# A change to a kernel

A Trainium2 kernel in raw Bass. Each change is traced through the code before it is run; then its result is given, and at the end why.

## The inputs

From the reference program:

~~~python
D_MODEL = 1024
BATCH = 1
SEQ = 512
DEPTH = 1
N_META = 16
BLOCK = 128
PAD = BLOCK - N_META
WINDOW = 128
A_HEADS = 8
A_KV_HEADS = 2
A_HEAD_DIM = 64
B_HEADS = 8
B_HEAD_DIM = 64
B_Q_RANK = 256
B_KV_RANK = 128
IDX_HEADS = 4
IDX_DIM = 64
TOPK_MAX = 256
N_BUCKETS = 32
MAX_DISTANCE = 128
TOTAL_HEADS = A_HEADS + B_HEADS
D_FF = -(-8 * D_MODEL // (3 * 256)) * 256
EPS = 1e-6
NEG = -1e30
IN_WIDTHS = (A_HEADS * A_HEAD_DIM, A_KV_HEADS * A_HEAD_DIM, A_KV_HEADS * A_HEAD_DIM,
             B_Q_RANK, B_KV_RANK, IDX_HEADS * IDX_DIM, IDX_DIM, IDX_HEADS, 2 * D_MODEL)
IN_SPLITS = tuple(sum(IN_WIDTHS[:i + 1]) for i in range(len(IN_WIDTHS) - 1))
D_IN = sum(IN_WIDTHS)
HEAD_DIM = 64
A_HEADS_2 = D_MODEL // 256
A_V_DIM = 2 * HEAD_DIM
A_WIDTH = A_HEADS_2 * A_V_DIM
B_HEADS_2 = D_MODEL // 128
B_KV_HEADS = max(1, B_HEADS_2 // 4)
B_GROUP = B_HEADS_2 // B_KV_HEADS
B_WIDTH = B_HEADS_2 * HEAD_DIM
D_FF_2 = -(-8 * D_MODEL // (3 * 256)) * 256
VA_W = A_WIDTH
def setup_inputs(seed=0):
    out = dict(first_inputs(seed))
    for name, value in second_inputs(seed + 1).items():
        if name != "x":
            out[name + "_2"] = value
    return out
def setup_inputs(seed=0):
    import zlib
    import numpy as np
    out = dict(_drawn_inputs(seed))
    spreads = {}
    factors = {'b_gates': 8.0,
     'q_norm_g': 8.0,
     'kv_norm_g': 4.826,
     'idx_k_ln_g': 3.27,
     'idx_k_ln_b': 5.704,
     'sinks': 8.0,
     'norm_mix_2': 3.536,
     'lambda_q1_2': 8.0,
     'lambda_k1_2': 3.091,
     'subln_gain_2': 6.679,
     'sink_logits_2': 64.0,
     'norm_ffn_2': 4.061,
     'norm_final_2': 8.052,
     'lambda_q2_2': 8.0,
     'lambda_k2_2': 8.0}
    for name, (base, spread) in spreads.items():
        noise = np.random.default_rng([zlib.crc32(name.encode()), seed]).standard_normal(out[name].shape)
        drawn = base * np.exp(spread * noise) if base else spread * noise
        out[name] = jnp.asarray(drawn.astype(out[name].dtype))
    for name, factor in factors.items():
        out[name] = (out[name] * factor).astype(out[name].dtype)
    return out
~~~

## The kernel

This version passes the check below. Parts that the changes do not touch are left out, as marked.

~~~python
from contextlib import ExitStack
import numpy as np
import concourse.bass as bass
from concourse import mybir
F32 = mybir.dt.float32
F32R = mybir.dt.float32r
BF16 = mybir.dt.bfloat16
I32 = mybir.dt.int32
ACT = mybir.ActivationFunctionType
ALU = mybir.AluOpType
AX_X = mybir.AxisListType.X
P = 128
D = 1024
KD = D // P
SEQ = 512
NB = SEQ // P
META = 16
NKEY = META + SEQ
MC = NB
# ... lines 20 to 23 left out
HD = 64
NH = 8
# ... lines 26 to 30 left out
QSCALE = HD ** -0.5
LAMBDA0 = 0.8 - 0.6
RSQRT_SEED = float(0x5F3759DF)
NEAR = 2 * P
LEN_A = NEAR + P - 1
LEN_B = NKEY + P - 1
# ... lines 37 to 46 left out
    for length, far in ((LEN_A, P), (LEN_B, 1 << 20)):
# ... lines 48 to 59 left out
PHASES = [("kv1", 4, KD, 1), ("bq1", 2, KD, 1), ("iq1", 2, KD, 1), ("aq1", 4, KD, 2), ("uq1", 4, 2, 1),
# ... lines 61 to 66 left out
PAIRS = {n: s // 2 for n, s, _, _ in PHASES}
# ... lines 68 to 85 left out
class Tally:
    def __init__(self, eng, sem):
        self.eng, self.sem, self.n, self.off = eng, sem, 0, 0
    def link(self, ins):
        ins.then_inc(self.sem, 1)
        self.n += 1
        self.eng.wait_ge(self.sem, self.off + self.n)
# ... lines 93 to 124 left out
        for h in range(NH):
            yield i, h, lo, n * P, w, m, bias, [(lo + c, w + P * c) for c in range(n)]
def two_banks(ap, width):
# ... lines 128 to 138 stand in the diff
        def sem(name):
            return ctx.enter_context(nc.semaphore(name))
        base = -(-nc.sbuf_base // 32) * 32
        top = [base]
        size = {F32: 4, F32R: 4, BF16: 2, I32: 4}
        def at(name, shape, offset, dt=F32):
            n = int(np.prod(shape[1:])) * size[dt]
            assert offset + n <= nc.sbuf_usable_end, (name, offset + n - nc.sbuf_usable_end)
            return nc.alloc_sbuf_tensor_at(name, shape, dt, offset=offset), -(-(offset + n) // 32) * 32
        def keep(name, shape, dt=F32):
            tensor, top[0] = at(name, shape, top[0], dt)
            return tensor
        hT = keep("hT", [P, KD, SEQ])
        stage = keep("stage", [P, 2, NFH * P])
        wh = keep("wh", [P, 2, NFH * P], F32R)
        wl = keep("wl", [P, 2, NFH * P], F32R)
        Rk = keep("Rk", [P, NKEY])
# ... lines 156 to 162 stand in the diff
        g12 = keep("g12", [P, KD])
        kvg = keep("kvg", [P, P])
        ikg = keep("ikg", [P, 2, HD])
        sinkb = keep("sinkb", [P, 2, NH])
        nsink = keep("nsink", [P, 2, NH])
# ... lines 168 to 173 stand in the diff
        iwn = keep("iwn", [P, NB, 4])
        negm = keep("negm", [P, 2 * NB * NH])
        rsum = keep("rsum", [P, 2 * NB * NH])
        st = keep("st", [P, 12, NH])
# ... lines 178 to 192 left out
        hn = keep("hn", [P, 2, KD, NKEY], F32R)
# ... lines 194 to 206 left out
        aqT, o = at("aqT", [P, 4, SEQ], ar0)
        biasA, o = at("biasA", [P, NH, NEAR], o)
        kz, o = at("kz", [P, NH, NKEY], ar0)
        biasB, o = at("biasB", [P, NH, NKEY], o)
        akz, o = at("akz", [P, 2, NKEY], o)
        avn, o = at("avn", [P, NB + 1, P], o)
        cT, o = at("cT", [P, NKEY], o)
# ... lines 214 to 216 left out
        acc, o = at("acc", [P, NB, NKEY], o1)
# ... lines 218 to 223 left out
        bkvT, o = at("bkvT", [P, NKEY], o2)
        ikwT, o = at("ikwT", [P, NKEY], o)
        avT, o = at("avT", [P, NKEY], o)
# ... lines 227 to 233 stand in the diff
        o = max(o, o3)
        causal, o = at("causal", [P, NKEY], o)
        assert o4 <= o
        tail = o
        qT, o = at("qT", [P, 4, SEQ], tail)
        selm, _ = at("selm", [P, NB, NKEY], o, BF16)
        diag, o6 = at("diag", [P, NB, P], o)
        sq, o6 = at("sq", [P, SEQ], o6)
# ... lines 242 to 247 left out
        bqg, o7 = at("bqg", [P, 2, 2, SEQ], o7, F32R)
# ... lines 249 to 276 left out
        psS = ctx.enter_context(nc.psum_tensor("psS", [P, 4, 512], F32))
# ... lines 278 to 283 left out
        psT = ctx.enter_context(nc.psum_tensor("psT", [P, 2, 512], F32))
        def fin_bank(n, half):
            return psS[:, n, :] if half == 0 else (psL[:, 0, :], psL[:, 1, :], psT[:, 0, :], psS[:, 0, :])[n]
        fA_row = nc.dram_tensor("bias_row_A", [NH, LEN_A], F32).ap()
        fB_row = nc.dram_tensor("bias_row_B", [NH, LEN_B], F32).ap()
        fA_dram = nc.dram_tensor("bias_by_distance_A", [P, NH, LEN_A + 1], F32).ap()
        fB_dram = nc.dram_tensor("bias_by_distance_B", [P, NH, LEN_B + 1], F32).ap()
        w_in = [sem(f"w_in{b}") for b in range(2)]
        hi = [sem(f"hi{b}") for b in range(2)]
        lo = [sem(f"lo{b}") for b in range(2)]
        mm = [sem(f"mm{b}") for b in range(2)]
        ev = [sem(f"ev{b}") for b in range(2)]
        x_in = [sem(f"x_in{q}") for q in range(4)]
        dve_own = sem("dve_own")
        pool_own = sem("pool_own")
        meta_in, g1_in, rows_in, tab_in, vec_in, wuk_in, lam_in, lam_sum = [
            sem(n) for n in "meta_in g1_in rows_in tab_in vec_in wuk_in lam_in lam_sum".split()]
        consts, zeros, gvec_t, gvec_ok, x_t, x_taken, xlo, x_sq, meta_sq, meta_ok, meta_t, metaT_ok, mhi, mlo = [
            sem(n) for n in "consts zeros gvec_t gvec_ok x_t x_taken xlo x_sq meta_sq meta_ok meta_t metaT_ok mhi mlo".split()]
        f_mm, fA_ok, f_row, f_out, bias_in = [sem(n) for n in "f_mm fA_ok f_row f_out bias_in".split()]
        diag_ok, bcast, R_ok, ssq_in, ssq_mm = [
            sem(n) for n in "diag_ok bcast R_ok ssq_in ssq_mm".split()]
        nat_t, nat_taken, nat_ok, key_t, key_taken, bqhi, bqlo = [
            sem(n) for n in "nat_t nat_taken nat_ok key_t key_taken bqhi bqlo".split()]
# ... lines 308 to 314 stand in the diff
            ph[n] = {k: sem(f"{n}_{k}") for k in "s neg p pt ptx pv meta es on".split()}
        oT_mm, o_hi, o_lo = [sem(n) for n in "oT_mm o_hi o_lo".split()]
        mix_ok, mix_hi, mix_lo, t_ok, hid_ok, hid_hi, hid_lo = [
            sem(n) for n in "mix_ok mix_hi mix_lo t_ok hid_ok hid_hi hid_lo".split()]
        h_sq, h_sq2, hg_hi, hg_lo = [sem(n) for n in "h_sq h_sq2 hg_hi hg_lo".split()]
        biasD_ok, biasW_ok, dist_ok, df_sum, y_sq, lam_e = [
            sem(n) for n in "biasD_ok biasW_ok dist_ok df_sum y_sq lam_e".split()]
        fin_gain, fin_rms, fin_out = sem("fin_gain"), sem("fin_rms"), sem("fin_out")
        fin_t, fin_ok = [sem("fin_t0"), sem("fin_t1")], [sem("fin_ok0"), sem("fin_ok1")]
# ... lines 324 to 329 left out
        def _(sp):
            def load(name, i, b, src, col, piece=0, width=P):
# ... lines 332 to 335 left out
                sp.dma_start(slot[:, :, piece:piece + width], src[:, :, bass.ds(col, width)]).then_inc(w_in[b], 16)
# ... lines 337 to 343 left out
            for name, n in ROWS[1:]:
                src = t[name].rearrange("a (k p) -> (a k) p", p=P) if len(t[name].shape) == 2 else t[name].rearrange("(k p) -> k p", p=P)
                sp.dma_start(rows[ROW[name]:ROW[name] + n, :], src).then_inc(rows_in, 16)
# ... lines 347 to 401 left out
        @block.gpsimd
        def _(pool):
            own = Tally(pool, pool_own)
# ... lines 405 to 411 stand in the diff
            own.link(pool.affine_select(out=mine8[:], in_=mine8[:], compare_op=ALU.is_ge, fill=0.0, base=META - 1,
                                        pattern=[[META, NH]], channel_multiplier=-1))
            own.link(pool.memset(tab[BUCKETS:BUCKETS + 1, :], NEG))
            own.link(pool.memset(Rk[:, 0:META], 1.0))
            pool.memset(ones[:], 1.0).then_inc(consts, 1)
            for l, name in enumerate(("sinks", "sink_logits_2")):
                src = t[name]
                pool.dma_start(sinkb[:, l, :], bass.AP(tensor=src.tensor, offset=0, ap=[[0, P], [1, NH]])).then_inc(vec_in, 16)
            pool.dma_start(kvg[:], bass.AP(tensor=t["kv_norm_g"].tensor, offset=0, ap=[[0, P], [1, P]])).then_inc(vec_in, 16)
            for n, name in enumerate(("idx_k_ln_g", "idx_k_ln_b")):
# ... lines 422 to 427 stand in the diff
            pool.affine_select(out=causal[:], in_=causal[:], compare_op=ALU.is_ge, fill=NEG, base=NKEY - P,
                               pattern=[[-1, NKEY]], channel_multiplier=1).then_inc(zeros, 1)
            def low(name, i, b):
                pool.wait_ge(hi[b], PAIR0[name] + i + 1)
                n = KC[name] * P
                pool.tensor_tensor(wl[:, b, 0:n], stage[:, b, 0:n], wh[:, b, 0:n].bitcast(F32), ALU.subtract).then_inc(lo[b], 1)
            def low_pair(name, i):
                low(name, i, 0)
                low(name, i, 1)
# ... lines 437 to 465 stand in the diff
                if j >= 3:
                    pool.wait_ge(ph["la"]["neg"], j - 2)
                pool.tensor_tensor(biasM[:, j % 3, 0:K], biasB[:, h, NKEY - K:NKEY], selm[:, i, 0:K], ALU.add).then_inc(biasM_ok, 1)
# ... lines 469 to 475 stand in the diff
            pool.wait_ge(ph["w1"]["neg"], NB * NH)
            for g in range(2):
                other = slice((1 - g) * HD, (2 - g) * HD)
                pool.memset(kz[other, :, :].rearrange("p (c g) k -> p c g k", g=2)[:, :, g, :], 0.0).then_inc(kz_zero, 1)
# ... lines 480 to 493 left out
            def bias_window(h0, h1):
                for h in range(h0, h1):
                    pool.tensor_scalar(biasW[:, h, META:META + WIN2], tmp[:, 0, 0:WIN2],
                                       -(2.0 ** -(h + 1.0)), None, ALU.mult).then_inc(biasW_ok, 1)
# ... lines 498 to 506 stand in the diff
            low_pair("qb2", 0)
            low_pair("qb2", 1)
            bias_block(0)
# ... lines 510 to 521 left out
        def _(act):
# ... lines 523 to 526 left out
            def high(name, i, b):
                act.wait_ge(w_in[b], 16 * (LOAD0[name] + LOADS[name]) + i * (16 * LOADS[name]))
                if not (name == "kv1" and isinstance(i, int) and i == 0):
                    act.wait_ge(mm[b], PAIR0[name] + i)
                n = KC[name] * P
                act.activation(wh[:, b, 0:n], stage[:, b, 0:n], ACT.Copy).then_inc(hi[b], 1)
            def high_next(name, i, last):
                if not last:
                    high(name, i + 1, 0)
                elif AFTER[name]:
                    high(AFTER[name], 0, 0)
            def only_high(name):
                if PAIRS[name] == 2:
                    high(name, 0, 1)
                    high_next(name, 0, False)
                elif PAIRS[name] > 2:
                    with act.Fori(0, PAIRS[name] - 1) as i:
                        high(name, i, 1)
                        high_next(name, i, False)
                high(name, PAIRS[name] - 1, 1)
                high_next(name, PAIRS[name] - 1, True)
            for k in range(KD):
# ... lines 549 to 553 left out
                act.activation(hT[:, k, :], x_bank(k), ACT.Copy).then_inc(x_taken, 1)
# ... lines 555 to 563 left out
            act.activation(hn[:, 0, :, 0:META], metaT[:, 0, :, :], ACT.Copy).then_inc(mhi, 1)
# ... lines 565 to 571 left out
                act.activation(junk[:], xin[:, n, :], ACT.Square, accum_out=st[:, 0, n:n + 1]).then_inc(x_sq, 1)
            high("kv1", 1, 0)
            act.wait_ge(lam_sum, 1)
# ... lines 575 to 602 stand in the diff
                        if step % 2 == 0:
                            high(f"gates{l}", step // 2, 1)
                        else:
                            high_next(f"gates{l}", step // 2, step == 2 * KD - 1)
# ... lines 607 to 620 left out
            def take_turn(p, n, width, dst):
# ... lines 622 to 624 left out
                act.activation(dst[:, n % 2, 0:width], psT[:, n % 2, 0:width], ACT.Copy).then_inc(p["ptx"], 1)
            def heads_high(m, dst, gain=1.0, before={}):
                for i in range(NB):
# ... lines 628 to 630 left out
                    act.activation(dst[:, 0, :, i * P:(i + 1) * P], psS[:, i, :].rearrange("p (c q) -> p c q", c=4),
                                   ACT.Copy, scale=gain).then_inc(o_hi, 1)
# ... lines 633 to 643 left out
            def odd_keys(c):
                act.wait_ge(kz_mm, c + 1)
                act.activation(as_halves(kz[HD:P, 2 * c + 1, :], NKEY), kz_banks(c)[HD:P, :, 0:NKEY // 2], ACT.Copy).then_inc(kz_odd, 1)
# ... lines 647 to 649 left out
            for c in (1, 3):
                act.wait_ge(vB_mm, c + 1)
                act.activation(vB[:, c, :], vB_bank(c), ACT.Copy).then_inc(vB_a, 1)
# ... lines 653 to 660 left out
            def branches(l):
                name, m0 = f"br{l}", (l - 1) * KD
                def pair(i, last):
# ... lines 664 to 667 left out
                    act.activation(mix[:, 0, bass.ds(i, 1), :], mix32[:, 2, :], ACT.Copy).then_inc(mix_hi, 1)
# ... lines 669 to 793 left out
        def _(v):
# ... lines 795 to 797 left out
            def low(name, i, b):
                if name in POOL_LOW:
                    return
                v.wait_ge(hi[b], PAIR0[name] + i + 1)
                n = KC[name] * P
                v.tensor_tensor(wl[:, b, 0:n], stage[:, b, 0:n], wh[:, b, 0:n].bitcast(F32), ALU.subtract).then_inc(lo[b], 1)
            def low_next(name, i, last):
                if not last:
                    low(name, i + 1, 0)
                elif AFTER[name]:
                    low(AFTER[name], 0, 0)
# ... lines 809 to 830 left out
            def x_low(k):
                g = ROW["attn_norm_g"] + k
                v.wait_ge(x_taken, k + 1)
                v.scalar_tensor_tensor(out=hn[:, 1, k, META:], in0=hT[:, k, :], scalar=gvec[:, g:g + 1],
                                       in1=hn[:, 0, k, META:].bitcast(F32), op0=ALU.mult, op1=ALU.subtract).then_inc(xlo, 1)
            v.wait_ge(gvec_t, 1)
            v.tensor_copy(gvec[:, 0:KD], psT[:, 1, 0:KD]).then_inc(gvec_ok, 1)
            v.wait_ge(gvec_ok, 1)
            def meta_low(count):
                v.wait_ge(mhi, count)
                v.tensor_tensor(hn[:, 1, :, 0:META], metaT[:, count - 1, :, :], hn[:, 0, :, 0:META].bitcast(F32), ALU.subtract).then_inc(mlo, 1)
# ... lines 842 to 853 left out
            v.tensor_copy(gvec[:, KD:], psT[:, 1, KD:NROWS]).then_inc(gvec_ok, 1)
# ... lines 855 to 878 left out
            v.wait_ge(consts, 1)
# ... lines 880 to 882 left out
            v.tensor_copy(R, psT[:, 1, :]).then_inc(R_ok, 1)
            v.wait_ge(R_ok, 1)
            def start_rest():
# ... lines 886 to 891 left out
                v.wait_ge(f_mm, 1)
                v.tensor_copy(fA[:], psL[0:NH, 0, 0:LEN_A]).then_inc(fA_ok, 1)
                v.wait_ge(f_mm, 2)
                v.tensor_copy(fB[:, 0:512], psL[0:NH, 1, :])
                v.tensor_copy(fB[:, 512:LEN_B], psT[0:NH, 0, 0:LEN_B - 512]).then_inc(fA_ok, 1)
# ... lines 897 to 899 left out
            def take_keys(name, i, b, dst):
                done(name, i, b)
                v.tensor_tensor(as_halves(dst, NKEY), psS[:, 2 * b:2 * b + 2, 0:NKEY // 2], as_halves(Rk[:], NKEY), ALU.mult).then_inc(ev[b], 1)
            def take_scaled(name, i, b, dst, by, scale=1.0):
                done(name, i, b)
                v.scalar_tensor_tensor(out=dst, in0=psL[:, b, :], scalar=scale, in1=by, op0=ALU.mult, op1=ALU.mult).then_inc(ev[b], 1)
            def split_keys(name, i, b, dst, again=0):
# ... lines 907 to 914 stand in the diff
                ins.then_inc(ev[b], 1)
            keys = [bkvT[:], ikwT[:], None, avT[:]]
            for i in range(2):
# ... lines 918 to 931 left out
            v.wait_ge(ev[0], PAIR0["bq1"] + 1)
            v.wait_ge(ev[1], PAIR0["bq1"] + 1)
            dv.link(v.tensor_tensor(sq[:], bqT[:, 0, :], bqT[:, 0, :], ALU.mult))
            dv.link(v.tensor_tensor(tmp[:, 0, :], bqT[:, 1, :], bqT[:, 1, :], ALU.mult))
            v.tensor_tensor(sq[:], sq[:], tmp[:, 0, :], ALU.add).then_inc(ssq_in, 1)
            v.wait_ge(zeros, 1)
            v.wait_ge(nat_t, 1)
            for n, dst in enumerate((cn, ikn, avn)):
                dv.link(v.tensor_copy(dst[:, 0:NB, :], psS[:, n, :].rearrange("p (c f) -> p c f", c=NB)))
# ... lines 941 to 952 stand in the diff
            dv.link(v.tensor_tensor(t5, cn[:], cn[:], ALU.mult))
            dv.link(v.tensor_reduce(st[:, 6, 0:NC], t5, AX_X, ALU.add))
            dv.link(v.tensor_scalar(st[:, 7, 0:NC], st[:, 6, 0:NC], 1.0 / P, EPS, ALU.mult, ALU.add))
            rsqrt(st[:, 7, 0:NC], rs[:, 0:NC], NC)
# ... lines 957 to 965 stand in the diff
            dv.link(v.tensor_reduce(st[:, 6, 0:NC], ik, AX_X, ALU.add))
            dv.link(v.tensor_scalar(st[:, 7, 0:NC], st[:, 6, 0:NC], 1.0 / HD, None, ALU.mult))
            dv.link(v.tensor_tensor(ikx[:], ik, spread(st[:, 7, 0:NC], HD), ALU.subtract))
            dv.link(v.tensor_tensor(t5, ikx[:], ikx[:], ALU.mult))
            dv.link(v.tensor_reduce(st[:, 6, 0:NC], t5, AX_X, ALU.add))
            dv.link(v.tensor_scalar(st[:, 7, 0:NC], st[:, 6, 0:NC], 1.0 / HD, EPS, ALU.mult, ALU.add))
            rsqrt(st[:, 7, 0:NC], rs[:, 0:NC], NC)
            dv.link(v.tensor_tensor(ikx[:], ikx[:], spread(rs[:, 0:NC], HD), ALU.mult))
            dv.link(v.tensor_tensor(ikx[:], ikx[:], ikg[:, 0, :].unsqueeze(1).broadcast_to([P, NC, HD]), ALU.mult))
# ... lines 975 to 1017 stand in the diff
                    if GATE_DONE[l][step] == j - 1:
                        name, (i, b) = f"gates{l}", divmod(step, 2)
# ... lines 1020 to 1022 left out
                        v.tensor_tensor(tmp[:, b, :], psL[:, b, :], R, ALU.mult).then_inc(ev[b], 1)
            best = st[:, 9, :]
            ROUNDS = TOPK // 8
            def top_rounds(j):
                blk, n = divmod(j, ROUNDS // 2)
                K = META + P * (blk + 1)
# ... lines 1029 to 1031 left out
                if n == ROUNDS // 2 - 1:
                    v.tensor_scalar(selm[:, blk, 0:K], acc[:, blk, 0:K], TAKEN / 2, NEG, ALU.is_gt, ALU.mult).then_inc(sel_ok, 1)
# ... lines 1034 to 1036 left out
            def sink_sum(p, l, i):
                v.wait_ge(p["neg"], NH * (i + 1))
                v.tensor_tensor(st[:, 2, :], sinkb[:, l, :], negm[:, i * NH:(i + 1) * NH], ALU.add).then_inc(p["es"], 1)
            def sink_normed(p, i, dst, turns):
# ... lines 1041 to 1044 left out
                v.tensor_tensor(dst[:, i, :].rearrange("p (h d) -> p h d", h=NH), psS[:, 2 * (i % 2) + 1, :].rearrange("p (h d) -> p h d", h=NH),
                                spread(st[:, 5, :], HD), ALU.mult).then_inc(p["on"], 1)
            def heads_low(m, dst, gain=1.0, before=None):
                for i in range(NB):
                    if before:
                        before(i)
                    v.wait_ge(o_hi, NB * m + i + 1)
                    c = slice(i * P, (i + 1) * P)
# ... lines 1053 to 1059 stand in the diff
                if j < len(units):
                    i, h, _, W, _ = units[j]
                    v.wait_ge(p["s"], j + 1)
# ... lines 1063 to 1071 left out
            def even_keys(c):
                v.wait_ge(kz_mm, c + 1)
                v.tensor_copy(as_halves(kz[0:HD, 2 * c, :], NKEY), kz_banks(c)[0:HD, :, 0:NKEY // 2]).then_inc(kz_even, 1)
# ... lines 1075 to 1082 left out
            v.tensor_tensor(vM[:].rearrange("p (h d) -> p h d", h=NH), vB_bank(NB).rearrange("p (h d) -> p h d", h=NH),
                            spread(mine8[:], HD), ALU.mult).then_inc(vB_d, 1)
            def stack_meta(p, u, cols, dst):
# ... lines 1086 to 1089 left out
                v.tensor_copy(dst[:, i % 2, h * META:(h + 1) * META], cols).then_inc(p["meta"], 1)
            units = list(latent_units())
            p = ph["la"]
            for j in range(len(units) + 5):
                if j < len(units):
                    i, h, K, _ = units[j]
# ... lines 1096 to 1104 left out
                if j >= NH + 4 and (j - 4) % NH == 0:
# ... lines 1106 to 1108 left out
                    v.tensor_tensor(on[:, i, :].rearrange("p (h d) -> p h d", h=NH), psL[:, i % 2, :].rearrange("p (h d) -> p h d", h=NH),
                                    spread(st[:, 5, :], HD), ALU.mult).then_inc(p["on"], 1)
            heads_low(1, oB)
            def branches(l):
                name, m0 = f"br{l}", (l - 1) * KD
                def pair(i, last):
                    low(name, i, 1)
                    done(name, i, 0)
                    v.scalar_tensor_tensor(out=mix32[:, 0, :], in0=gate[:, bass.ds(i, 1), :], scalar=1.0, in1=psL[:, 0, :],
                                           op0=ALU.add, op1=ALU.mult).then_inc(ev[0], 1)
                    low_next(name, i, last)
                    done(name, i, 1)
                    v.scalar_tensor_tensor(out=mix32[:, 1, :], in0=gate[:, bass.ds(i + KD, 1), :], scalar=1.0, in1=psL[:, 1, :],
                                           op0=ALU.add, op1=ALU.mult).then_inc(ev[1], 1)
                    for b in range(2):
                        v.wait_ge(ev[b], PAIR0[name] + i + 1)
                    v.tensor_tensor(mix32[:, 2, :], mix32[:, 0, :], mix32[:, 1, :], ALU.add).then_inc(mix_ok, 1)
# ... lines 1126 to 1363 left out
        def _(pe):
            def product(name, i, b, x, meta=0, made=None, between={}):
                pe.wait_ge(lo[b], PAIR0[name] + i + 1)
                if not (name == "kv1" and isinstance(i, int) and i == 0):
                    pe.wait_ge(ev[b], PAIR0[name] + i)
                kc = KC[name]
                parts = [(psL[:, b, :], META, NKEY)] if x is hn else [(psL[:, b, :], 0, SEQ)]
                if meta:
                    half = NKEY // 2
                    parts = [(psS[:, 2 * b + 1, 0:half], half, NKEY), (psS[:, 2 * b, 0:half], 0, half)]
                for m, (dst, c0, c1) in enumerate(parts):
                    if m and meta > 1:
                        pe.wait_ge(mlo, meta - 1)
                    for k in range(kc):
                        if (m, k) in between:
                            between[m, k]()
                        if made and m == 0:
                            pe.wait_ge(made[0], made[1] + k + 1)
                        for n, (w, part) in enumerate(((wh, 0), (wh, 1), (wl, 0))):
                            ins = pe.matmul(dst, w[:, b, k * P:(k + 1) * P], x[:, part, k, c0:c1], start=k + n == 0, stop=k == kc - 1 and n == 2)
                ins.then_inc(mm[b], 1)
            def products(name, x, first=0, meta=0, made=None):
                if made:
                    product(name, first, 0, x, made=made)
                    product(name, first, 1, x)
                    first += 1
                if PAIRS[name] - first > 2:
                    with pe.Fori(first, PAIRS[name]) as i:
                        for b in range(2):
                            product(name, i, b, x, meta=meta)
                else:
                    for i in range(first, PAIRS[name]):
                        for b in range(2):
                            product(name, i, b, x, meta=meta)
# ... lines 1398 to 1403 left out
            pe.wait_ge(consts, 1)
            pe.wait_ge(g1_in, 16)
            pe.transpose(psT[:, 1, 0:KD], rows[0:KD, :], ident[0:KD, 0:KD]).then_inc(gvec_t, 1)
            def meta_columns():
# ... lines 1408 to 1415 left out
                pe.transpose(psT[:, 1, 0:NROWS], rows[:], ident[0:NROWS, 0:NROWS]).then_inc(gvec_t, 1)
# ... lines 1417 to 1430 left out
            pe.matmul(psL[0:NH, 0, 0:LEN_A], tab[:, 0:NH], hotA[:], start=True, stop=True).then_inc(f_mm, 1)
            pe.matmul(psL[0:NH, 1, :], tab[:, NH:2 * NH], hotB[:, 0:512], start=True, stop=True)
            pe.matmul(psT[0:NH, 0, 0:LEN_B - 512], tab[:, NH:2 * NH], hotB[:, 512:LEN_B], start=True, stop=True).then_inc(f_mm, 1)
            products("kv1", hn, first=1, meta=1)
            pe.wait_ge(fA_ok, 2)
# ... lines 1436 to 1438 left out
            for n, src in enumerate((bkvT, ikwT, avT)):
                for c in range(NB):
                    pe.transpose(psS[:, n, c * P:(c + 1) * P], src[:, META + c * P:META + (c + 1) * P], ident[:])
                ins = pe.transpose(psT[0:META, 0, n * P:(n + 1) * P], src[:, 0:META], ident[:])
            ins.then_inc(nat_t, 1)
            products("iq1", hn)
# ... lines 1445 to 1451 stand in the diff
                for c in range(NB):
# ... lines 1453 to 1480 stand in the diff
                    if k0 == 0:
                        pe.wait_ge(lo[b], PAIR0[name] + i + 1)
                        pe.wait_ge(ev[b], PAIR0[name] + i)
# ... lines 1484 to 1494 left out
            def heads_out(m, src, normed=None, counts=(), before=None):
                for i in range(NB):
# ... lines 1497 to 1499 left out
                        pe.wait_ge(normed, counts[i])
                    if m == 3:
                        pe.wait_ge(o_lo, 2 * NB + i + 1)
# ... lines 1503 to 1508 stand in the diff
            for j in range(len(units) + 3):
                if j < len(units):
                    i, h, k0, W, _ = units[j]
                    if j >= 2:
                        pe.wait_ge(p["neg"], j - 1)
                    pe.matmul(psS[:, 2 * (j % 2), 0:W], aqT[:, h % 4, i * P:(i + 1) * P], akz[:, h // 4, k0:k0 + W], start=True, stop=True).then_inc(p["s"], 1)
# ... lines 1515 to 1542 left out
            def head_values(c):
                if c == NB:
                    pe.wait_ge(cm8_ok, 1)
# ... lines 1546 to 1560 left out
            pe.wait_ge(sel_ok, NB)
# ... lines 1562 to 1564 left out
            for j in range(len(units) + 4):
                if j < len(units):
                    i, h, K, _ = units[j]
# ... lines 1568 to 1638 left out
            product("kv2", 0, 0, hn, meta=3, made=(hg_lo, KD), between={(1, 2): sums_of_both})
            product("kv2", 0, 1, hn, meta=1, between={(1, 1): spread_both})
            products("kv2", hn, first=1, meta=1)
# ... lines 1642 to 1648 stand in the diff
                ins = pe.transpose(psT[:, 0, h * P:(h + 1) * P], vm8[:, h].rearrange("p h m -> p (h m)"), ident[:])
# ... lines 1650 to 1655 stand in the diff
            pe.transpose(psT[:, 1, 0:P], vm8[:, 4].rearrange("p h m -> p (h m)"), ident[:]).then_inc(nat_t, 1)
            products("qa2", hn, first=1)
            products("qb2", hn)
# ... lines 1659 to 1662 left out
            for j in range(16 + 4):
                if j < 16:
                    i, h = divmod(j, 4)
                    for m in range(2):
# ... lines 1667 to 1672 left out
                        pe.matmul(psS[:, 2 * m + 1, 0:NKEY // 2], q, kaT[r, h, NKEY // 2:NKEY], start=True, stop=True).then_inc(p["s"], 1)
# ... lines 1674 to 1694 left out
            for j in range(len(units) + 4):
# ... lines 1696 to 1720 left out
                for n, u, i in turns_at(j - 3):
                    pe.wait_ge(p["ptx"], n + 1)
                    if u is None:
                        pe.matmul(psS[:, 2 * (i % 2) + 1, :], PTb[:, n % 2, 0:P], vbM[:], start=False, stop=True, skip_group_check=True).then_inc(p["pv"], 1)
# ... lines 1725 to 1772 left out
~~~

## The check

Each version is built for the chip and then run in the instruction-level simulator with its race detector on. The run must end, and the outputs must be finite and agree with the reference within bounds. A version can fail by a data race, a semaphore race, a deadlock, NaN or inf, wrong values, a read of memory that it has not written, or a refusal by the build. The simulator fills memory that was never written with NaN and refuses most reads of bytes that still belong to an earlier tile.

## Change 1, to the kernel above

~~~diff
--- before.py
+++ after.py
@@ -128,11 +128,11 @@
     return ap[:, :, 0:width // 2] if width > 512 else ap[:, 0, 0:width]
 def as_halves(ap, width):
     return ap.rearrange("p (a b) -> p a b", a=2) if width > 512 else ap
-GATE_QUARTERS = {1: [1] * 6 + [2] * 29, 2: [4] + [2] * 24 + [1] * 10 + [2]}
+GATE_QUARTERS = {1: [5] + [1] * 7 + [2] * 26, 2: [4] + [2] * 24 + [1] * 10 + [2]}
 GATE_START = {l: [n for n, c in enumerate(q) for _ in range(c)][0::4] for l, q in GATE_QUARTERS.items()}
 GATE_DONE = {l: [n for n, c in enumerate(q) for _ in range(c)][3::4] for l, q in GATE_QUARTERS.items()}
 assert all(sum(q) == 4 * 2 * KD for q in GATE_QUARTERS.values())
-UQ_AFTER = {3: (0, 1), 7: (1, 0), 11: (1, 1)}
+GATE_EARLY = 4
 Y_NORM = [8, 10, 12, 14]
 def build(nc, t, out):
     with ExitStack() as ctx:
@@ -156,7 +156,6 @@
         R = Rk[:, META:NKEY]
         tmp = keep("tmp", [P, 2, SEQ])
         ident = keep("ident", [P, P])
-        identb = keep("identb", [P, P], BF16)
         ones = keep("ones", [P, P])
         gvec = keep("gvec", [P, NROWS])
         bhalf = keep("bhalf", [P, 2 * KD])
@@ -168,6 +167,7 @@
         tab = keep("tab", [BUCKETS + 1, 2 * NH])
         wuv = keep("wuv", [P, NH * HD])
         wuk = keep("wuk", [P, NH * HD])
+        ikz = keep("ikz", [P, 2, NKEY])
         cm8 = keep("cm8", [P, NH, META])
         mine8 = keep("mine8", [P, NH])
         metaT = keep("metaT", [P, 2, KD, META])
@@ -227,7 +227,6 @@
         ikn, o = at("ikn", [P, NB + 1, P], o)
         ikx, o = at("ikx", [P, NB + 1, HD], o)
         iqT, o3 = at("iqT", [P, 2, SEQ], o2)
-        ikz, o3 = at("ikz", [P, 2, NKEY], o3)
         relu, o3 = at("relu", [P, 2, NKEY], o3)
         on, o4 = at("on", [P, NB, SEQ], o2)
         PTa, o4 = at("PTa", [P, 2, NEAR], o4)
@@ -308,7 +307,7 @@
         kz_mm, kz_even, kz_odd, kz_zero, vB_mm, vB_a, vB_d, cm8_ok, biasM_ok, vm8_ok = [
             sem(n) for n in "kz_mm kz_even kz_odd kz_zero vB_mm vB_a vB_d cm8_ok biasM_ok vm8_ok".split()]
         lg_mm, lg_taken, lg_used = [sem(n) for n in "lg_mm lg_taken lg_used".split()]
-        sel_ok = sem("sel_ok")
+        sel_ok, keys_zero = sem("sel_ok"), sem("keys_zero")
         th_ok = [sem(f"th_ok{b}") for b in range(2)]
         ph = {}
         for n in ("w1", "la", "df", "w2"):
@@ -405,7 +404,6 @@
             own.link(pool.memset(ident[:], 0.0))
             own.link(pool.affine_select(out=ident[:], in_=ident[:], compare_op=ALU.not_equal, fill=1.0, base=0,
                                         pattern=[[-1, P]], channel_multiplier=1))
-            own.link(pool.tensor_copy(identb[:], ident[:]))
             own.link(pool.memset(mine8[:], 1.0))
             own.link(pool.affine_select(out=mine8[:], in_=mine8[:], compare_op=ALU.is_ge, fill=0.0, base=0,
                                         pattern=[[-META, NH]], channel_multiplier=1))
@@ -422,6 +420,13 @@
                 pool.dma_start(ikg[:, n, :], bass.AP(tensor=t[name].tensor, offset=0, ap=[[0, P], [1, HD]])).then_inc(vec_in, 16)
             for n, name in enumerate(("lambda_q1_2", "lambda_k1_2", "lambda_q2_2", "lambda_k2_2")):
                 pool.dma_start(lam4[:, n, :], bass.AP(tensor=t[name].tensor, offset=0, ap=[[0, P], [1, HD]])).then_inc(lam_in, 16)
+            pool.wait_ge(consts, 1)
+            zeroed = 0
+            for tile_ in (akz, ikz):
+                for g in range(2):
+                    pool.memset(tile_[(1 - g) * HD:(2 - g) * HD, g, :], 0.0).then_inc(keys_zero, 1)
+                    zeroed += 1
+                    pool.wait_ge(keys_zero, zeroed)
             for tile_ in (cn, ikn, avn):
                 pool.memset(tile_[:, MC, :], 0.0)
             own.link(pool.memset(causal[:], 0.0))
@@ -437,29 +442,33 @@
             def lows(name):
                 with pool.Fori(0, PAIRS[name]) as i:
                     low_pair(name, i)
-            def copies(row, dram, length):
-                pool.dma_start(dram[:, :, 0:length], row.unsqueeze(0).broadcast_to([P, NH, length])).then_inc(f_out, 16)
-            def windows(dram, length, tile_, width):
+            def copies(row, dram, length, h0, h1):
+                pool.dma_start(dram[:, h0:h1, 0:length], row[h0:h1].unsqueeze(0).broadcast_to([P, h1 - h0, length])).then_inc(f_out, 16)
+            def windows(dram, length, tile_, width, h0, h1):
                 pitch = NH * (length + 1)
-                src = bass.AP(tensor=dram.tensor, offset=P - 1, ap=[[pitch - 1, P], [length + 1, NH], [1, width]])
-                pool.dma_start(tile_[:], src).then_inc(bias_in, 16)
+                src = bass.AP(tensor=dram.tensor, offset=P - 1 + h0 * (length + 1), ap=[[pitch - 1, P], [length + 1, h1 - h0], [1, width]])
+                pool.dma_start(tile_[:, h0:h1, :], src).then_inc(bias_in, 16)
             pool.wait_ge(fA_ok, 2)
             pool.dma_start(fA_row[:], fA[:]).then_inc(f_row, 16)
             pool.dma_start(fB_row[:], fB[:]).then_inc(f_row, 16)
             pool.wait_ge(f_row, 2 * 16)
-            copies(fA_row, fA_dram, LEN_A)
-            copies(fB_row, fB_dram, LEN_B)
+            copies(fA_row, fA_dram, LEN_A, 0, NH)
             low_pair("iq1", 0)
-            pool.wait_ge(f_out, 2 * 16)
-            windows(fA_dram, LEN_A, biasA, NEAR)
+            pool.wait_ge(f_out, 16)
+            windows(fA_dram, LEN_A, biasA, NEAR, 0, NH)
             low_pair("aq1", 0)
-            windows(fB_dram, LEN_B, biasB, NKEY)
             low_pair("aq1", 1)
+            pool.wait_ge(key_taken, 2)
+            pool.tensor_copy(cm8[:], cT[:, 0:META].unsqueeze(1).broadcast_to([P, NH, META])).then_inc(cm8_ok, 1)
             low_pair("uq1", 0)
             low_pair("uq1", 1)
-            pool.wait_ge(key_taken, 1)
-            pool.tensor_copy(cm8[:], cT[:, 0:META].unsqueeze(1).broadcast_to([P, NH, META])).then_inc(cm8_ok, 1)
-            lows("gates1")
+            for i in range(PAIRS["gates1"]):
+                if 1 <= i < 5:
+                    copies(fB_row, fB_dram, LEN_B, 2 * i - 2, 2 * i)
+                if 2 <= i < 6:
+                    pool.wait_ge(f_out, 16 * i)
+                    windows(fB_dram, LEN_B, biasB, NKEY, 2 * i - 4, 2 * i - 2)
+                low_pair("gates1", i)
             def mask_bias(j):
                 i, h, K, _ = la_units[j]
                 pool.wait_ge(sel_ok, i + 1)
@@ -469,7 +478,7 @@
             la_units = list(latent_units())
             for b in range(2):
                 pool.wait_ge(mm[b], PAIR0["br1"])
-            pool.wait_ge(bias_in, 2 * 16)
+            pool.wait_ge(bias_in, 5 * 16)
             for j in range(3):
                 mask_bias(j)
             pool.wait_ge(biasM_ok, 3)
@@ -498,9 +507,9 @@
             for b in range(2):
                 pool.wait_ge(ev[b], PAIR0["kv2"] + 4)
             pool.tensor_copy(vm8[:, 0:4], vaT[:, :, 0:META].unsqueeze(2).broadcast_to([P, 4, NH, META])).then_inc(vm8_ok, 1)
+            low_pair("qa2", 0)
             pool.wait_ge(ev[1], PAIR0["kv2"] + 5)
             pool.tensor_copy(vm8[:, 4], vbT[:, 0:META].unsqueeze(1).broadcast_to([P, NH, META])).then_inc(vm8_ok, 1)
-            low_pair("qa2", 0)
             low_pair("qa2", 1)
             pool.wait_ge(dist_ok, 2)
             pool.memset(biasD[:, :, 0:META], 0.0)
@@ -575,28 +584,41 @@
             act.activation(lam[:, 2:4], lam[:, 0:2], ACT.Exp).then_inc(lam_e, 1)
             high("kv1", 1, 1)
             high_next("kv1", 1, True)
-            for name in ("bq1", "iq1", "aq1"):
-                only_high(name)
+            only_high("bq1")
+            high("iq1", 0, 1)
             act.wait_ge(ssq_in, 1)
             for k in range(2):
                 g = ROW["q_norm_g"] + k
                 act.activation(bqg[:, 0, k, :], bqT[:, k, :], ACT.Copy, scale=gvec[:, g:g + 1]).then_inc(bqhi, 1)
+            for i in range(2):
+                high("aq1", 0, i)
+            high("aq1", 1, 0)
+            act.wait_ge(key_t, 1)
+            act.activation(cT[:, META:NKEY], psS[:, 0, :], ACT.Copy)
+            act.activation(cT[:, 0:META], psT[:, 0, 0:META], ACT.Copy).then_inc(key_taken, 1)
+            def relu_of(u0, u1):
+                for u in range(u0, u1):
+                    K = META + P * (u // 4 + 1)
+                    act.wait_ge(lg_mm, u + 1)
+                    if u >= 2:
+                        act.wait_ge(lg_used, u - 1)
+                    src = psS[:, 2 * (u % 2):2 * (u % 2) + 2, :]
+                    if K > 512:
+                        act.activation(relu[:, u % 2, :].rearrange("p (a b) -> p a b", a=2), src[:, :, 0:K // 2], ACT.Relu).then_inc(lg_taken, 1)
+                    else:
+                        act.activation(relu[:, u % 2, 0:K], src[:, 0, 0:K], ACT.Relu).then_inc(lg_taken, 1)
+            high("aq1", 1, 1)
+            relu_of(0, 4)
+            high("uq1", 0, 0)
+            relu_of(4, 8)
             high("uq1", 0, 1)
+            relu_of(8, 9)
             high("uq1", 1, 0)
-            for u in range(4 * NB):
-                K = META + P * (u // 4 + 1)
-                act.wait_ge(lg_mm, u + 1)
-                if u >= 2:
-                    act.wait_ge(lg_used, u - 1)
-                src = psS[:, 2 * (u % 2):2 * (u % 2) + 2, :]
-                if K > 512:
-                    act.activation(relu[:, u % 2, :].rearrange("p (a b) -> p a b", a=2), src[:, :, 0:K // 2], ACT.Relu).then_inc(lg_taken, 1)
-                else:
-                    act.activation(relu[:, u % 2, 0:K], src[:, 0, 0:K], ACT.Relu).then_inc(lg_taken, 1)
-                if u == 5:
-                    high("uq1", 1, 1)
-                if u == 9:
-                    high_next("uq1", 1, True)
+            relu_of(9, 10)
+            high("uq1", 1, 1)
+            relu_of(10, 11)
+            high("gates1", 0, 0)
+            relu_of(11, 16)
             def gate_high(l, j):
                 for step in range(2 * KD):
                     if GATE_START[l][step] == j:
@@ -907,8 +929,8 @@
                 done(name, i, b)
                 for g in range(2):
                     mine, other = slice(g * HD, (g + 1) * HD), slice((1 - g) * HD, (2 - g) * HD)
-                    v.memset(dst[other, g, :], 0.0)
                     if again:
+                        v.memset(dst[other, g, :], 0.0)
                         v.tensor_copy(dst[mine, g, NKEY:NKEY + again], psS[mine, 2 * b, 0:again])
                     ins = v.tensor_tensor(as_halves(dst[mine, g, 0:NKEY], NKEY), psS[mine, 2 * b:2 * b + 2, 0:NKEY // 2],
                                           as_halves(Rk[mine, :], NKEY), ALU.mult)
@@ -941,12 +963,6 @@
                 ins = v.tensor_copy(dst[0:META, MC, :], psT[0:META, 0, n * P:(n + 1) * P])
             ins.then_inc(nat_taken, 1)
             v.wait_ge(nat_taken, 1)
-            low("iq1", 0, 1)
-            take_scaled("iq1", 0, 0, iqT[:, 0, :], R)
-            low_next("iq1", 0, True)
-            take_scaled("iq1", 0, 1, iqT[:, 1, :], R)
-            low("aq1", 0, 1)
-            take_scaled("aq1", 0, 0, aqT[:, 0, :], R, QSCALE)
             NC = NB + 1
             flat = tmp[:, :, :].rearrange("p a n -> p (a n)")
             t5 = flat[:, 0:NC * P].rearrange("p (c f) -> p c f", c=NC)
@@ -957,9 +973,7 @@
             dv.link(v.tensor_tensor(cn[:], cn[:], spread(rs[:, 0:NC], P), ALU.mult))
             v.wait_ge(vec_in, 80)
             v.tensor_tensor(cn[:], cn[:], kvg[:].unsqueeze(1).broadcast_to([P, NC, P]), ALU.mult).then_inc(nat_ok, 1)
-            low_next("aq1", 0, False)
-            take_scaled("aq1", 0, 1, aqT[:, 1, :], R, QSCALE)
-            low("aq1", 1, 1)
+            take_scaled("iq1", 0, 0, iqT[:, 0, :], R)
             t5 = flat[:, 0:NC * HD].rearrange("p (c f) -> p c f", c=NC)
             ik = ikn[:, :, 0:HD]
             dv.link(v.tensor_scalar(iwn[:], ikn[:, 0:NB, HD:HD + 4], (4 * HD) ** -0.5, None, ALU.mult))
@@ -975,43 +989,49 @@
             for c in range(2):
                 ins = v.tensor_tensor(ikn[:, :, c * HD:(c + 1) * HD], ikx[:], ikg[:, 1, :].unsqueeze(1).broadcast_to([P, NC, HD]), ALU.add)
             ins.then_inc(nat_ok, 1)
-            take_scaled("aq1", 1, 0, aqT[:, 2, :], R, QSCALE)
-            low_next("aq1", 1, True)
+            take_scaled("iq1", 0, 1, iqT[:, 1, :], R)
             v.wait_ge(ssq_mm, 1)
             dv.link(v.tensor_scalar(st[:, 7, 0:4], psT[:, 1, 0:4], 1.0 / 256, EPS, ALU.mult, ALU.add))
             rsqrt(st[:, 7, 0:4], rs[:, 0:4], 4)
             diagonals(diag, rs[:, 0:4]).then_inc(diag_ok, 1)
+            take_scaled("aq1", 0, 0, aqT[:, 0, :], R, QSCALE)
+            v.wait_ge(key_t, 1)
+            for g in range(2):
+                mine = slice(g * HD, (g + 1) * HD)
+                v.tensor_copy(ikz[mine, g, META:NKEY], psS[mine, 1, :])
+                ins = v.tensor_copy(ikz[mine, g, 0:META], psT[mine, 0, META:2 * META])
+            ins.then_inc(key_taken, 1)
             v.wait_ge(bqhi, 2)
             for k in range(2):
                 g = ROW["q_norm_g"] + k
                 v.scalar_tensor_tensor(out=bqg[:, 1, k, :], in0=bqT[:, k, :], scalar=gvec[:, g:g + 1], in1=bqg[:, 0, k, :].bitcast(F32),
                                        op0=ALU.mult, op1=ALU.subtract).then_inc(bqlo, 1)
-            take_scaled("aq1", 1, 1, aqT[:, 3, :], R, QSCALE)
-            low("uq1", 0, 1)
-            v.wait_ge(key_t, 1)
-            v.tensor_copy(cT[:, META:NKEY], psS[:, 0, :])
-            v.tensor_copy(cT[:, 0:META], psT[:, 0, 0:META])
-            for g in range(2):
-                mine, other = slice(g * HD, (g + 1) * HD), slice((1 - g) * HD, (2 - g) * HD)
-                v.memset(ikz[other, g, :], 0.0)
-                v.tensor_copy(ikz[mine, g, META:NKEY], psS[mine, 1, :])
-                ins = v.tensor_copy(ikz[mine, g, 0:META], psT[mine, 0, META:2 * META])
-            ins.then_inc(key_taken, 1)
+            take_scaled("aq1", 0, 1, aqT[:, 1, :], R, QSCALE)
             v.wait_ge(bcast, 2)
             v.tensor_copy(sq[:], psT[:, 1, :]).then_inc(R_ok, 1)
             v.wait_ge(R_ok, 2)
+            v.wait_ge(bqlo, 2)
+            def add_logits(u0, u1):
+                for u in range(u0, u1):
+                    i, h = divmod(u, 4)
+                    K = META + P * (i + 1)
+                    v.wait_ge(lg_taken, u + 1)
+                    if h:
+                        v.wait_ge(lg_used, u)
+                    v.scalar_tensor_tensor(out=acc[:, i, 0:K], in0=relu[:, u % 2, 0:K], scalar=iwn[:, i, h:h + 1],
+                                           in1=acc[:, i, 0:K] if h else causal[:, NKEY - K:NKEY], op0=ALU.mult, op1=ALU.add).then_inc(lg_used, 1)
+            add_logits(0, 4)
+            take_scaled("aq1", 1, 0, aqT[:, 2, :], R, QSCALE)
+            add_logits(4, 8)
+            take_scaled("aq1", 1, 1, aqT[:, 3, :], R, QSCALE)
             take_scaled("uq1", 0, 0, qT[:, 0, :], sq[:], QSCALE)
-            for u in range(4 * NB):
-                i, h = divmod(u, 4)
-                K = META + P * (i + 1)
-                v.wait_ge(lg_taken, u + 1)
-                if h:
-                    v.wait_ge(lg_used, u)
-                v.scalar_tensor_tensor(out=acc[:, i, 0:K], in0=relu[:, u % 2, 0:K], scalar=iwn[:, i, h:h + 1],
-                                       in1=acc[:, i, 0:K] if h else causal[:, NKEY - K:NKEY], op0=ALU.mult, op1=ALU.add).then_inc(lg_used, 1)
-                if u in UQ_AFTER:
-                    n, b = UQ_AFTER[u]
-                    take_scaled("uq1", n, b, qT[:, 2 * n + b, :], sq[:], QSCALE)
+            add_logits(8, 9)
+            take_scaled("uq1", 0, 1, qT[:, 1, :], sq[:], QSCALE)
+            add_logits(9, 11)
+            take_scaled("uq1", 1, 0, qT[:, 2, :], sq[:], QSCALE)
+            add_logits(11, 12)
+            take_scaled("uq1", 1, 1, qT[:, 3, :], sq[:], QSCALE)
+            add_logits(12, 16)
             v.wait_ge(lg_used, 4 * NB)
             def gate_part(l, j):
                 for step in range(2 * KD):
@@ -1053,7 +1073,7 @@
                     v.scalar_tensor_tensor(out=dst[:, 1, :, c], in0=psS[:, i, :].rearrange("p (c q) -> p c q", c=4), scalar=gain,
                                            in1=dst[:, 0, :, c].bitcast(F32), op0=ALU.mult, op1=ALU.subtract).then_inc(o_lo, 1)
             dv.link(v.tensor_scalar(nsink[:], sinkb[:], -1.0, None, ALU.mult))
-            v.wait_ge(bias_in, 2 * 16)
+            v.wait_ge(bias_in, 16)
             units = list(window1_units())
             p = ph["w1"]
             for j in range(len(units) + 4):
@@ -1445,7 +1465,7 @@
             pe.wait_ge(ssq_in, 1)
             pe.wait_ge(R_ok, 1)
             sums(sq, 0).then_inc(ssq_mm, 1)
-            products("aq1", hn)
+            product("aq1", 0, 0, hn)
             pe.wait_ge(nat_ok, 2)
             pe.wait_ge(nat_taken, 1)
             for n, src in enumerate((cn, ikn)):
@@ -1453,28 +1473,43 @@
                     pe.transpose(psS[:, n, c * P:(c + 1) * P], src[:, c, :], ident[:])
                 ins = pe.transpose(psT[:, 0, n * META:(n + 1) * META], src[0:META, MC, :], ident[0:META, 0:META])
             ins.then_inc(key_t, 1)
+            product("aq1", 0, 1, hn)
             pe.wait_ge(diag_ok, 2)
             spread_rms(1, diag).then_inc(bcast, 1)
+            def logits(u):
+                def unit():
+                    i, h = divmod(u, 4)
+                    K = META + P * (i + 1)
+                    if u == 0:
+                        pe.wait_ge(key_taken, 2)
+                        pe.wait_ge(keys_zero, 4)
+                    if u >= 2:
+                        pe.wait_ge(lg_taken, u - 1)
+                    q = iqT[:, h // 2, i * P:(i + 1) * P]
+                    if K > 512:
+                        pe.matmul(psS[:, 2 * (u % 2), 0:K // 2], q, ikz[:, h % 2, 0:K // 2], start=True, stop=True)
+                        ins = pe.matmul(psS[:, 2 * (u % 2) + 1, 0:K // 2], q, ikz[:, h % 2, K // 2:K], start=True, stop=True)
+                    else:
+                        ins = pe.matmul(psS[:, 2 * (u % 2), 0:K], q, ikz[:, h % 2, 0:K], start=True, stop=True)
+                    ins.then_inc(lg_mm, 1)
+                return unit
+            product("aq1", 1, 0, hn, between={(0, 4 + n): logits(n) for n in range(4)})
+            product("aq1", 1, 1, hn, between={(0, 1 + 2 * n): logits(4 + n) for n in range(4)})
             pe.wait_ge(bqlo, 2)
             product("uq1", 0, 0, bqg)
-            pe.wait_ge(key_taken, 1)
-            for u in range(4 * NB):
-                i, h = divmod(u, 4)
-                K = META + P * (i + 1)
-                if u >= 2:
-                    pe.wait_ge(lg_taken, u - 1)
-                q = iqT[:, h // 2, i * P:(i + 1) * P]
-                if K > 512:
-                    pe.matmul(psS[:, 2 * (u % 2), 0:K // 2], q, ikz[:, h % 2, 0:K // 2], start=True, stop=True)
-                    ins = pe.matmul(psS[:, 2 * (u % 2) + 1, 0:K // 2], q, ikz[:, h % 2, K // 2:K], start=True, stop=True)
-                else:
-                    ins = pe.matmul(psS[:, 2 * (u % 2), 0:K], q, ikz[:, h % 2, 0:K], start=True, stop=True)
-                ins.then_inc(lg_mm, 1)
-                if u in UQ_AFTER:
-                    product("uq1", *UQ_AFTER[u], bqg)
+            logits(8)()
+            product("uq1", 0, 1, bqg)
+            logits(9)()
+            product("uq1", 1, 0, bqg)
+            logits(10)()
+            logits(11)()
+            product("uq1", 1, 1, bqg)
+            logits(12)()
+            logits(13)()
             def gate_quarters(l, j, part):
                 name, before, count = f"gates{l}", sum(GATE_QUARTERS[l][:j]), (GATE_QUARTERS[l] + [0, 0])[j]
                 mine = range(before, before + count - count // 2) if part == 0 else range(before + count - count // 2, before + count)
+                mine = [quarter for quarter in mine if l == 2 or quarter >= GATE_EARLY]
                 for quarter in mine:
                     i, b = divmod(quarter // 4, 2)
                     k0 = quarter % 4 * (KD // 4)
@@ -1503,6 +1538,7 @@
                     for c in range(4):
                         ins = pe.transpose(psS[:, i, c * P:(c + 1) * P], src[:, i, c * P:(c + 1) * P], ident[:])
                     ins.then_inc(oT_mm, 1)
+            product("gates1", 0, 0, hn, between={(0, 2): logits(14), (0, 5): logits(15)})
             pe.wait_ge(lg_taken, 4 * NB)
             units = list(window1_units())
             p = ph["w1"]
@@ -1642,7 +1678,7 @@
             product("qa2", 0, 0, hn)
             for b in range(2):
                 pe.wait_ge(ev[b], PAIR0["qa2"])
-            pe.wait_ge(vm8_ok, 2)
+            pe.wait_ge(vm8_ok, 1)
             for h in range(4):
                 for c in range(NB):
                     pe.transpose(psS[:, h, c * P:(c + 1) * P], vaT[:, h, META + c * P:META + (c + 1) * P], ident[:])
@@ -1650,6 +1686,7 @@
             ins.then_inc(nat_t, 1)
             product("qa2", 0, 1, hn)
             pe.wait_ge(nat_taken, 2)
+            pe.wait_ge(vm8_ok, 2)
             pe.wait_ge(R_ok, 4)
             for c in range(NB):
                 pe.transpose(psS[:, 0, c * P:(c + 1) * P], vbT[:, META + c * P:META + (c + 1) * P], ident[:])
~~~

### Trace

1. Inventory, in diff order.
- `GATE_QUARTERS[1]` is reshaped, `UQ_AFTER` goes, and `GATE_EARLY` is new.
- `identb` goes. `ikz` moves from the arena to `keep`, so `relu`, `causal` and `tail` shift.
- New semaphore `keys_zero`. Pool zeroes the unused halves of `akz` and `ikz`.
- Pool splits `copies`/`windows` by heads. Bias B is made inside the `gates1` loop, with new counts on `f_out` and `bias_in`.
- `cm8` waits `key_taken` 2, and `vm8` is split around `low_pair("qa2", 0)`.
- ACT gets a new order of `high`, `cT` copies out of PSUM, and `relu_of`.
- DVE: fewer memsets, moved `take_scaled`, and `add_logits`.
- PE: `logits` inside products, and an early `gates1` product.

2. Gate schedule. 5 + 7 + 52 = 64 = 4·2·8, so the assert holds. The list has 34 entries and the `[0, 0]` tail allows index 35, while w1 on PE reaches j = 34. Quarters 0..3 are skipped through `quarter >= GATE_EARLY` and supplied by `product("gates1", 0, 0, ...)`. Trip 0 then holds only quarter 4, which is pair (0, 1). `GATE_DONE` for step 0 is 0, so DVE takes it at j = 1, after that product. The counts agree.

3. Arena. From o2, `bkvT`, `ikwT` and `avT` end at 6336, `ikn` at 8896, `ikx` at 10176. `iqT` ends at 4096, and `relu` now covers 4096..8320. Does `relu` destroy live `ikn`? `iwn` is taken from `ikn` by DVE before `nat_ok` 2. The transposes of `ikn` precede every `logits` on PE, and ACT writes `relu` only after `lg_mm`. Ordered.

4. `o = max(o, o3)` is now 10176, so `causal` begins there. `PTa` ends at 8192 + 2048 = 10240, and 64 bytes overlap. `assert o4 <= o` runs after `causal` is placed (12288), so it holds. DVE's shown reads of `causal` are in `add_logits`, and DVE passes `v.wait_ge(lg_used, 4 * NB)` before the w1 units that lead to `PTa`. Closed for the printed lines. What lies early under `akz` is left out, and so is the full space total; growth is about 4224 - 256 - 2368 = 1600 bytes.

5. Zeroes. For g = 0 Pool clears partitions 64..127 and DVE writes 0..63; for g = 1 the reverse. PE holds `pe.wait_ge(keys_zero, 4)` at u = 0 before reading `ikz`, and w1 reads `akz` later on PE. The `again` path keeps its memset. No NaN arises here.

6. Is there a cycle between ACT, PE, DVE and Pool?
- `aq1` (0,0) needs `ev[0]` from `iq1` (0,0), which now comes before `nat_ok` 2. Then come `key_t`, `aq1` (0,1) and `bcast` 2.
- u = 0 needs `key_taken` 2, given by ACT and DVE after `key_t`. u = 2 needs `lg_taken` 1.
- ACT's relu 2 needs `lg_used` 1. DVE gets there after `aq1` (0,1), `bcast` and `bqlo`, all available.
- Pool's `cm8` follows `low_pair("aq1", 1)`. Its hi[1] comes from `high("aq1", 1, 1)`, before `relu_of(0, 4)`.

7. Middle and end. `high("uq1", 0, 1)` waits for `aq1` (1,1), whose last embedded logit 7 wants `lg_taken` 6; relu 5 has `lg_used` 4. Logit 9 wants 8 and relu 7 precedes it. `high("uq1", 1, 1)` precedes relu 10. `high("gates1", 0, 0)` precedes relu 11, and logits 14 and 15 want 13 and 14, which `relu_of(11, 16)` supplies. No cycle.

8. Key evacuation. ACT reads `psT[:, 0, 0:META]` and DVE reads `psT[mine, 0, META:2 * META]`, both gated only by `key_t`. They use the same bank and the same quadrants, and nothing orders them. The Trainium skill's PSUM page counts reads against reads of one bank × quadrant as a collision. This is a real chip hazard. Whether the check treats two reads as a race is not shown. The printed `kz` copies share banks but use disjoint quadrants. The point stays open.

9. Bias B on Pool, by hand. Before the loop `f_out` = 16, and it is waited in full.
- i = 1: `copies` heads 0:2, no wait.
- i = 2: `copies` heads 2:4, then `pool.wait_ge(f_out, 16 * i)` = 32, then `windows` reads heads 0:2.

Increments issued by then total 16 + 16 + 16 = 48. Does the value 32 prove that heads 0:2 landed? Between the two copies Pool runs only `low_pair("gates1", 1)`, which waits on `hi`. Nothing waits for the first copy.

10. Each of these Pool DMAs raises its semaphore by sixteen separate engine completions. The Trainium skill's DMA page says that two DMAs in flight on one semaphore let a wait pass before the earlier has fully landed, and that sharing a queue gives no completion order. So 32 can be met by, say, 12 increments of the first copy and 4 of the second. The same holds at i = 3 (issued 64, wait 48) and i = 4 (issued 80, wait 64). At i = 5 issued and waited are both 80. When the wait passes early, `windows` reads `fB_dram` bytes still being written.

11. `bias_in`. DVE waits 16, for window A alone. Pool's first B window comes at i = 2, after `low(gates1, 1, 1)`. Its hi[1] is raised at w1 step 4 (`GATE_START` of step 2 is index 8, entry 4), which presumably follows DVE's wait, but ACT's w1 loop is left out. The later wait 5·16 equals all issued: 1 + 4 windows.

12. `vm8_ok`: PE waits 1 before the `vm8[:, 0:4]` transposes and 2 before `vm8[:, 4]`. Pool raises them in that order, and `qa2` hi needs only finished kv2 products. Closed.

13. Weighing. The dataflow has no cycle and no unwritten operand on the printed lines. Two order faults remain. The shared `psT` bank is met earlier, but is only two reads. The `f_out` waits of 32, 48 and 64 can be met by increments of different DMAs. The passing kernel keeps separate semaphores for early loads (`g1_in` beside `rows_in`, four `x_in`), and its printed DMA waits on `f_row`, `f_out` and `bias_in` took the full totals, which the new waits give up. The forecast is a semaphore race on `f_out`, with the PSUM bank as the rival. A pass remains possible if the simulator takes one queue's DMAs in order.

Verdict before the run: it fails with a semaphore race (chance of passing: 36 in 100).

### Result

The version failed with a data race.

~~~text
PsumBankConflict: PSUM bank conflict (core 0): DVE READ(psT) and the earlier Activation READ(psT) both use PSUM bank 6, partitions 0-31, and nothing orders them: the earlier instruction is Activation instruction #41 and engine DVE is only synchronized with Activation instructions through #37.
Prior Instruction I-1054 : ACT Activation out=[dt.float32@cT_104_set:[[528, 128], [1, 16]]] in=[dt.float32@psT_set:[[1024, 128], [1, 16]], 0, 1, 0] func=ActivationFunctionType.Copy  update:S[key_taken]++1
Current Instruction I-3218 : DVE TensorCopy out=[dt.float32@ikz_67_set:[[1056, 64], [1, 16]]] in=[dt.float32@psT_set+16:[[1024, 64], [1, 16]]] 
~~~

## Trying a fix

Step 8: ACT #41 reads `psT[:, 0, 0:META]`, DVE's I-3218 reads its columns 16 onward, both in bank 6; DVE knows ACT only through #37. DVE must wait for ACT's `key_taken`. The `f_out` waits of steps 9 and 10, a separate ordering fault, are mended by issuing each copy after them.

~~~diff
--- before.py
+++ after.py
@@ -464,9 +464,9 @@
             low_pair("uq1", 1)
             for i in range(PAIRS["gates1"]):
-                if 1 <= i < 5:
-                    copies(fB_row, fB_dram, LEN_B, 2 * i - 2, 2 * i)
                 if 2 <= i < 6:
                     pool.wait_ge(f_out, 16 * i)
                     windows(fB_dram, LEN_B, biasB, NKEY, 2 * i - 4, 2 * i - 2)
+                if 1 <= i < 5:
+                    copies(fB_row, fB_dram, LEN_B, 2 * i - 2, 2 * i)
                 low_pair("gates1", i)
             def mask_bias(j):
@@ -997,4 +997,5 @@
             take_scaled("aq1", 0, 0, aqT[:, 0, :], R, QSCALE)
             v.wait_ge(key_t, 1)
+            v.wait_ge(key_taken, 1)
             for g in range(2):
                 mine = slice(g * HD, (g + 1) * HD)
~~~

DVE's own increment of `key_taken` follows its wait, so 1 can only be ACT's. ACT needs nothing from DVE that lies behind that wait: its `aq1` high waits on products before `key_t`, so no cycle. Each `f_out` wait of 32 to 80 now equals all issued, and the heads copied and read are disjoint. The risk left is a hidden fault: the `bias_in` wait of 16 beside later windows, or arena reuse under `akz` in left-out lines. Chance of passing: 66 in 100.

The patched version passed the check.

The run confirms the two hunks together; none was run alone, so the `f_out` reorder is not proven to be needed by the check, and the patched version was not run on a chip. The added wait cures the bank fault. It gives up the overlap of both engines' key evacuation, and holds back the `psS[mine, 1, :]` copies too, which touch bank 3. Placed directly before the first `psT` copy, it would spare the first of them.

## Why change 1 failed

The rule comes from the message and from the Trainium skill's PSUM page: two engines on one bank and quadrant collide, reads against reads included. Disjoint columns do not help. Before the change DVE made all these copies in its own stream, so no second engine read the bank. A chip would be harmed if the reads overlap in time: the page measured wrong data and `PSUM_COLLISION` for ScalarE reads against VectorE reads. That overlap in this kernel is not run.

The trace in hindsight. Step 8 found the exact pair and then left it open with "Whether the check treats two reads as a race is not shown". The result reports it as a data race, and the PSUM page that the step cites includes reads against reads.

Step 13 dismissed this fault as "only two reads" and forecast `f_out`, though it had itself noted that the bank is met earlier.

The `f_out` argument of steps 9 and 10 recounts correctly: 48 issued against a wait of 32. The message does not mention it, and the patched version changed it together with the bank fault, so no run shows it as a failure by itself.

Step 11 let DVE's wait for 16 on the shared `bias_in` rest on a presumed order. The patched version keeps that wait and passes, but part of the code that would order it before the later windows, ACT's w1 loop, is left out.

To carry over. When a change moves one of several PSUM evacuations to another engine, list the bank and quadrants of every access on both sides. Two reads by different engines of disjoint columns in one bank and quadrant still have to be ordered, as by a semaphore, or be placed in separate banks or quadrants.
